# A change to a kernel

A Trainium2 kernel in raw Bass. Each change is traced through the code before it is run; then its result is given, and at the end why.

## The inputs

From the reference program:

~~~python
D_MODEL = 1024
BATCH = 1
SEQ = 512
DEPTH = 2
N_A_LAYERS = DEPTH // 2
N_B_LAYERS = DEPTH - N_A_LAYERS
D_SSM = D_MODEL
SSM_GROUP = 16
N_GROUPS = D_SSM // SSM_GROUP
STATE = 64
N_HEADS = 16
HEAD_DIM = 64
D_ATT = N_HEADS * HEAD_DIM
D_FF = 2816
CONV_W = 3
Q_BLOCK = 128
EPS = 1e-6
DT_MIN = 1e-3
DT_MAX = 1e-1
CTX_LEN = 256
GRID_W = 64
ROPE_BASE = 10000.0
GQA_HEADS = 8
GQA_KV_HEADS = 2
GQA_HEAD_DIM = 64
MLA_HEADS = 8
MLA_Q_RANK = 256
MLA_KV_RANK = 128
MLA_NOPE_DIM = 64
MLA_ROPE_DIM = 32
MLA_V_DIM = 64
ATTN_WIDTH = GQA_HEADS * GQA_HEAD_DIM + MLA_HEADS * MLA_V_DIM
ATTN_SPLITS = (GQA_HEADS * GQA_HEAD_DIM, GQA_KV_HEADS * GQA_HEAD_DIM, GQA_KV_HEADS * GQA_HEAD_DIM,
               MLA_Q_RANK, MLA_KV_RANK, MLA_ROPE_DIM, ATTN_WIDTH)
ATTN_IN = (GQA_HEADS + 2 * GQA_KV_HEADS) * GQA_HEAD_DIM + MLA_Q_RANK + MLA_KV_RANK + MLA_ROPE_DIM + ATTN_WIDTH
HY_WIDTH = D_MODEL
HY_ORDER = 2
HY_SHORT = 3
HY_BANDS = 16
HY_EMB = 1 + 2 * HY_BANDS
HY_FFN = 64
def setup_inputs(seed=0):
    out = dict(first_inputs(seed))
    for name, value in second_inputs(seed + 1).items():
        if name != "x":
            out[name + "_2"] = value
    return out
def setup_inputs(seed=0):
    import zlib
    import numpy as np
    out = dict(_drawn_inputs(seed))
    spreads = {}
    factors = {'norm_mix': 5.403,
     'norm_ffn': 2.794,
     'norm_kv': 5.363,
     'norm_final': 2.871,
     'ssm_a_re': 8.0,
     'ssm_b_re': 3.208,
     'ssm_b_im': 3.172,
     'ssm_c_re': 3.218,
     'ssm_c_im': 3.164,
     'ffn_conv_b': 8.0,
     'ctx_2': 3.129,
     'ada_b_2': 4.483,
     'norm_w_2': 4.952,
     'attn_q_norm_2': 8.0,
     'attn_k_norm_2': 8.0,
     'mla_q_norm_2': 8.0,
     'mla_kv_norm_2': 8.0,
     'hy_conv_b_2': 21.495,
     'hy_ffn_b1_2': 4.393,
     'hy_ffn_b2_2': 3.472,
     'hy_freq_2': 8.0}
    for name, (base, spread) in spreads.items():
        noise = np.random.default_rng([zlib.crc32(name.encode()), seed]).standard_normal(out[name].shape)
        drawn = base * np.exp(spread * noise) if base else spread * noise
        out[name] = __import__('jax').numpy.asarray(drawn.astype(out[name].dtype))
    for name, factor in factors.items():
        out[name] = (out[name] * factor).astype(out[name].dtype)
    return out
~~~

## The kernel

This version passes the check below. Parts that the changes do not touch are left out, as marked.

~~~python
from contextlib import ExitStack
import numpy as np
import concourse.bass as bass
from concourse import mybir
ALU = mybir.AluOpType
# ... lines 6 to 11 stand in the diff
L = 512
LC = 256
LA = LC + L
F = 2816
FT = F // P
# ... lines 17 to 19 left out
NC_ = L // CH
HEADS = 16
HD = 64
# ... lines 23 to 28 stand in the diff
PI_MID = float(np.float32(TWO_PI - 6.28125))
PI_LO = float(np.float32(TWO_PI - 6.28125 - np.float64(np.float32(TWO_PI - 6.28125))))
ROUND = 12582912.0
PI_SAFE = 3.1415925
COLS = {}
# ... lines 34 to 42 left out
def build(nc, A, out, dbg=None):
    ctx = ExitStack()
    with ctx:
        def sb(name, w):
            return ctx.enter_context(nc.sbuf_tensor(name, [P, w], F32))
# ... lines 48 to 56 stand in the diff
        rms = sb("rms", L)
        scr = sb("scr", 4 * L)
# ... lines 59 to 65 stand in the diff
            return mats[:, MATS[n] * P:(MATS[n] + 1) * P]
        def col(n, i=0, r=P):
            return cols[0:r, COLS[n] + i:COLS[n] + i + 1]
# ... lines 69 to 77 stand in the diff
            "spec_in0", "spec_in1", "spec_used", "os_ready", "yw_dve", "yw_pool", "cs_ready", "zs_ready", "z_ready", "gate2",
            "out_done", "ctx_in", "dft_in", "phase", "kpe_ready", "qkv_ready", "arg_ready", "dbg")}
        freed, filled, last_release, tile = [0] * 8, [0] * 8, [None] * 8, {}
        turn = [0]
        def take(pe, key, bank=None, n=1, release=None):
            if bank is None:
                bank = turn[0] % 8
                turn[0] += 1
            for r in {last_release[b] for b in range(bank, bank + n)} - {None}:
                pe.wait_ge(*r)
            filled[bank] += 1
            if release is None:
                freed[bank] += 1
                release = (bank_free[bank], freed[bank])
            for b in range(bank, bank + n):
                last_release[b] = release
            assert key not in tile, key
            tile[key] = (bank, filled[bank], release)
            return psum[:, bank:bank + n, :] if n > 1 else psum[:, bank, :]
        def ps(key, n=1):
            b = tile[key][0]
            return psum[:, b:b + n, :] if n > 1 else psum[:, b, :]
        def full(key):
            return bank_full[tile[key][0]], tile[key][1]
        def free(key):
            return tile[key][2]
        def fills(ins, key):
# ... lines 105 to 122 stand in the diff
        P1, P2, XS, CAO = 0, 8192, 16384, 20544
        BA = bigv(P1, 8192).rearrange("p (r g m) -> p r g m", r=2, g=GH)
# ... lines 125 to 135 left out
        PW = sq[:, 1024:1600].rearrange("p (r j g) -> p r j g", r=2, j=9)
        RTMP = sq[:, 1600:1728].rearrange("p (a r g) -> p a r g", a=2, r=2)
        A8 = sq[:, 1728:1856].rearrange("p (a r g) -> p a r g", a=2, r=2)
        CC = scr[:, 0:1024].rearrange("p (r g h) -> p r g h", r=2, g=GH)
        CT = scr[:, 1024:2048].rearrange("p (r g h) -> p r g h", r=2, g=GH)
# ... lines 141 to 151 stand in the diff
        O = bigv(16384, 4096).rearrange("p (k t) -> p k t", k=KT)
        ZW = 1280
# ... lines 154 to 159 left out
        QM = bigv(0, 4096).rearrange("p (h t) -> p h t", h=8)
# ... lines 161 to 172 left out
        KPE = Hb[:, 0:LA]
# ... lines 174 to 187 left out
        OCS = sq[:, 0:1024].rearrange("p (a n) -> p a n", a=2)
# ... lines 189 to 217 left out
        def _(pe):
            n_sq = [0]
            nh = [0]
            def norm(name):
                src, n, m, _ = norm_src(name)
                o = take(pe, ("norm", name))
                for k in range(len(src)):
                    pe.wait_ge(S["sq_ready"], n_sq[0] + 1)
                    n_sq[0] += 1
                    i = pe.matmul(o[:, 0:n], mat(m), sq[:, (k % 4) * L:(k % 4) * L + n], start=k == 0,
                                  stop=k == len(src) - 1)
                    if k < len(src) - 1:
                        i.then_inc(S["sq_used"], 1)
                fills(i, ("norm", name))
            def x_release(base, m):
                return None if base is None else (S["x_ready"], base + m + 1)
            def lin(name, w, nb, src, kts=KT, wait=None, n=L, ms=2, x_base=None):
                for p_ in range(nb):
                    s, wp = panel(pe, w[p_][:, :], kts)
                    for m in range(ms):
                        key = (name, ms * p_ + m)
                        o = take(pe, key, release=x_release(x_base, ms * p_ + m))
                        for k in range(kts):
                            if wait and p_ == 0 and m == 0:
                                wait(k)
                            i = pe.matmul(o[:, 0:n], wp[:, k, m * P:(m + 1) * P], src(k), start=k == 0,
                                          stop=k == kts - 1)
                        fills(i, key)
                    panel_done(s, full(key))
            def h_wait(k):
                pe.wait_ge(S["h_ready"], nh[0] + k + 1)
            pe.wait_ge(S["consts_in"], 32)
            norm("mix0")
            for nb in range(4):
                s, wp = panel(pe, A["ssm_w_in"][nb][:, :], KT)
                for jt in range(2):
                    key = ("u", nb, jt)
                    o = take(pe, key)
                    for jj in range(2):
                        for k in range(KT):
                            if nb == 0 and jt == 0 and jj == 0:
                                h_wait(k)
# ... lines 260 to 265 left out
            for t in range(16):
                key = ("bt", t)
                o = take(pe, key)
                if t == 0:
                    pe.wait_ge(S["ba_ready"], 1)
# ... lines 271 to 274 left out
            for t in range(8):
                key = ("U", t)
                if t == 0:
                    for nb in range(4):
                        for jt in range(2):
                            pe.wait_ge(*free(("u", nb, jt)))
# ... lines 281 to 303 left out
            for t in range(16):
                key = ("K", t)
                o = take(pe, key)
                if t == 0:
                    pe.wait_ge(S["ca_ready"], 1)
# ... lines 309 to 316 left out
            pe.wait_ge(S["t_in"], 128)
            for t in range(8):
                key = ("Y", t)
                o = take(pe, key)
                if t == 0:
                    pe.wait_ge(S["x_states"], 1)
                for g_ in range(4):
                    gi = 4 * t + g_
                    for gh in range(2):
                        h0, g = gh * 64, gh * GH + gi
                        dst = o[h0:h0 + 64, g_ * P:(g_ + 1) * P]
# ... lines 328 to 333 left out
            for m in range(8):
# ... lines 335 to 337 left out
                if m == 0:
                    for t in range(8):
                        pe.wait_ge(*free(("Y", t)))
                for jo in range(CH):
                    i = pe.transpose(o[:, jo * 64:jo * 64 + 64], YTM[h0:h0 + 64, jo, ci * P:(ci + 1) * P],
                                     mat("ident")[h0:h0 + 64, h0:h0 + 64])
                fills(i, key)
# ... lines 345 to 383 stand in the diff
                for tp in range(2):
                    key = ("v", nb, tp)
                    o = take(pe, key)
# ... lines 387 to 395 left out
            lin("q", A["attn_w_q"], 4, lambda k: H[:, k, :], wait=h_wait)
# ... lines 397 to 399 left out
            def scores(h):
                key = ("z", h)
                o = take(pe, key, bank=3 * (h % 2), n=3)
                if h == 0:
                    pe.wait_ge(S["masks_ready"], 2)
# ... lines 405 to 422 left out
            def values(h):
                if h == 0:
                    for nb in range(4):
                        for tp in range(2):
                            pe.wait_ge(*free(("v", nb, tp)))
# ... lines 428 to 448 left out
            lin("wo", A["attn_w_o"], 4, lambda k: O[:, k, :], wait=o_wait, x_base=16)
# ... lines 450 to 452 left out
            pe.wait_ge(S["h_ready"], nh[0] + 16)
            nh[0] += 16
            norm("nw0")
            pe.wait_ge(S["h_ready"], nh[0] + 8)
# ... lines 457 to 459 left out
            s, wp = panel(pe, A["in_kv"][0][:, :], KT)
# ... lines 461 to 477 left out
            s, wp = panel(pe, A["in_ckv"][0][:, :], KT, width=160)
# ... lines 479 to 495 left out
            s, wp = panel(pe, A["mla_w_uq"][0][:, :], 2, width=768)
# ... lines 497 to 503 left out
            s, wp = panel(pe, A["mla_w_ukv"][0][:, :], 1, width=1024)
# ... lines 505 to 515 left out
            for h in range(9):
                key = ("rotm", h)
                o = take(pe, key)
                if h < 8:
                    pe.wait_ge(*free(("qm", h)))
                    src = QM[64:96, h, :]
                else:
                    pe.wait_ge(*free(("kpe", 1)))
                    src = KPE[64:96, LC:LA]
# ... lines 525 to 577 left out
            lin("wo2", A["attn_w_out"], 4, lambda k: G2[:, k, :], wait=o2_wait, x_base=32)
# ... lines 579 to 585 left out
            pe.wait_ge(S["hid_one"], 1)
# ... lines 587 to 614 left out
            for w in ("z0", "z1", "z2", "zg"):
                lin(w, A["hy_in"][4 * ("z0", "z1", "z2", "zg").index(w):], 4, lambda k: H[:, k, :],
                    wait=h_wait if w == "z0" else None)
# ... lines 618 to 669 left out
            lin("wo3", A["hy_w_out"], 4, lambda k: Z0[:, k, :], wait=z_wait, x_base=40)
            norm("final2")
        @block.sync
        def _(sp):
            def put(dst, src, s):
                sp.dma_start(dst, src).then_inc(S[s], 16)
            put(X[:, :, :], A["x"][:, :, :], "x_in")
            put(mats[:, :], A["mats"][:, :], "consts_in")
            put(cols[:, :], A["cols"][:, :], "consts_in")
# ... lines 679 to 688 stand in the diff
        @block.scalar
        def _(act):
# ... lines 691 to 697 left out
            def norm(name, ready=None):
                src, n, _, d = norm_src(name)
                for k, s in enumerate(src):
                    if ready:
                        ready(k)
                    if k >= 4:
                        act.wait_ge(S["sq_used"], n_used[0] + k - 3)
                    act.activation(sq[:, (k % 4) * L:(k % 4) * L + n], s, ACT.Square).then_inc(S["sq_ready"], 1)
                n_used[0] += len(src) - 1
                act.wait_ge(*full(("norm", name)))
                frees(act.activation(rms[:, 0:n], ps(("norm", name))[:, 0:n], ACT.Sqrt, bias=eps, scale=1.0 / d),
                      ("norm", name))
# ... lines 710 to 720 left out
            act.activation(SM[:, 3, :], SM[:, 2, :], ACT.Exp).then_inc(S["ssm_par_act"], 1)
            act.wait_ge(S["arg_ready"], 1)
            act.activation(SM[:, 6, :], SM[:, 4, :], ACT.Exp).then_inc(S["ssm_par_act"], 1)
            act.activation(SM[:, 7:9, :], SM[:, 9:11, :], ACT.Sin).then_inc(S["ssm_par_act"], 1)
# ... lines 725 to 746 left out
            act.wait_ge(S["t_zero"], 1)
            act.wait_ge(S["k_diag"], 2)
            for j in range(CH):
                act.dma_start(T[16 * j:16 * j + 16, :, 16 * j:P], KA[0:16, :, 0:P - 16 * j]).then_inc(S["t_in"], 16)
            act.wait_ge(S["t_in"], 128)
            for t in range(8):
                key = ("Y", t)
                act.wait_ge(*full(key))
                frees(act.activation(YTM[:, :, 64 * t:64 * t + 64].rearrange("p j (g h) -> p g j h", g=4),
                                     ps(key).rearrange("p (g j h) -> p g j h", g=4, j=CH), ACT.Gelu_apprx_tanh), key)
            for m in range(8):
# ... lines 758 to 774 stand in the diff
                        act.wait_ge(S["silu_ready"], FT * l + m - 1)
                    act.wait_ge(*full((f"up{l}", 2 * m)))
# ... lines 777 to 785 stand in the diff
            for t in range(8):
                key = ("k", t)
                act.wait_ge(*full(key))
                step(act.activation(KZ[0:64, 2 * t, :], ps(key)[0:64, :], ACT.Copy))
# ... lines 790 to 816 left out
            n_x[0] += 8
            ffn(1)
            norm("final", ready=x_wait)
            n_x[0] += 8
            act.wait_ge(S["ctx_in"], 16)
            act.wait_ge(S["h_ready"], 48)
            norm("ctx")
            act.wait_ge(S["h_ready"], 56)
            norm("nw0")
            for t in range(4):
                evac(("qa", t), QA[:, t, :])
            evac(("ka", 0), KA2[:, 0:LC], src=ps(("ka", 0))[:, 0:LC])
            evac(("ka", 1), KA2[:, LC:LA])
            for t2 in range(2):
                evac(("va", t2), VA[:, 3 * t2:3 * t2 + 3, :].rearrange("p s n -> p (s n)"), src=ps(("va", t2))[:, 0:384])
# ... lines 832 to 858 left out
            def sm_evac(n):
# ... lines 860 to 862 left out
                evac(("pt", n), PT[:, :, qt * P:(qt + 1) * P].rearrange("p (a s) n -> p a s n", a=2),
                     src=ps(("pt", n), 2)[:, :, 0:384].rearrange("p a (s n) -> p a s n", s=3))
# ... lines 865 to 879 left out
            norm("nw1", ready=x_wait)
# ... lines 881 to 896 left out
            def z_odd(o_, hf):
                for f in range(2):
                    u = 4 * o_ + 2 * hf + f
                    if u:
                        act.wait_ge(S["cs_ready"], 2 * u)
                        act.wait_ge(*free(("sp", u - 1, 0)))
                        act.wait_ge(*free(("sp", u - 1, 2)))
                    for a, i in ((1, 0), (3, 1)):
                        evac(("sp", u, a), OCS[:, i, :])
            def z_skip(o_, hf):
                for c in range(4):
# ... lines 908 to 911 left out
                    act.activation(rms[:, 0:L] if k % 2 else sq[:, 1024:1536], Z0[:, k, :], ACT.Copy,
                                   scale=col("skip", 8 * o_ + k)).then_inc(S["zs_ready"], 1)
# ... lines 914 to 925 left out
            norm("final2", ready=x_wait)
        @block.gpsimd
        def _(pool):
            steps = [0]
            def step(i):
                i.then_inc(S["pool_step"], 1)
                steps[0] += 1
            def own():
                pool.wait_ge(S["pool_step"], steps[0])
            pool.wait_ge(S["ssm_in"], 48)
            pool.wait_ge(S["pw_ready"], 1)
# ... lines 937 to 951 left out
            pool.dma_start(scr[0:16, 0:64], A["ssm_d"][:, :]).then_inc(S["d_in"], 16)
            pool.sem_inc(S["ca_ready"], 1)
            pool.wait_ge(*full(("bt", 15)))
            pool.memset(bigv(P1, 8192), 0.0).then_inc(S["t_zero"], 1)
            pool.wait_ge(S["d_in"], 16)
            dg = CT[0:16, :, :, :].rearrange("p r g h -> p (r g) h")
            pool.tensor_tensor(dg, mat("ident")[0:16, 0:16].rearrange("p (a h) -> p a h", a=1).broadcast_to([16, G, GS]),
                               scr[0:16, 0:64].rearrange("p (g a) -> p g a", a=1).broadcast_to([16, G, GS]), ALU.mult) \
                .then_inc(S["k_diag"], 1)
            for t in range(16):
# ... lines 962 to 978 stand in the diff
            pool.dma_start(XC[:, :, :], A["ctx"][:, :, :]).then_inc(S["ctx_in"], 16)
            pool.dma_start(ROPE[:, :, :], A["rope"][:, :, :]).then_inc(S["rope_in"], 16)
# ... lines 981 to 991 left out
            pool.dma_start(small[0:64, 0:128], A["hy_w12"][:, :]).then_inc(S["hid_in"], 16)
            pool.dma_start(EMB[0:33, :], A["emb"][:, :]).then_inc(S["hid_in"], 16)
            pool.dma_start(W3[0:65, :], A["hy_w3"][:, :]).then_inc(S["hid_in"], 16)
            pool.dma_start(DFT[:, :], A["dft"][:, :]).then_inc(S["dft_in"], 16)
            pool.dma_start(DEC[:, :, :], A["decay"][:, :, :]).then_inc(S["dec_in"], 16)
            pool.memset(HID[64:65, 1, :], 1.0).then_inc(S["hid_one"], 1)
# ... lines 998 to 1016 left out
            for u in range(8):
# ... lines 1018 to 1028 left out
                pool.wait_ge(*free(("sp", u, 0)))
                pool.wait_ge(*free(("sp", u, 2)))
# ... lines 1031 to 1043 left out
        def _(dve):
# ... lines 1045 to 1050 left out
            TT, TS, STT = dve.tensor_tensor, dve.tensor_scalar, dve.scalar_tensor_tensor
            def inv_rms(name):
                _, n, _, _ = norm_src(name)
                dve.wait_ge(*free(("norm", name)))
                step(dve.reciprocal(rms[:, 0:n], rms[:, 0:n]))
                own()
                return rms[:, 0:n]
            def norm(name, gain, dst, shift=None, sig="h_ready"):
                src, n, _, _ = norm_src(name)
                r = inv_rms(name)
                for k, s in enumerate(src):
                    if shift is None:
                        STT(dst(k), s if not name == "mix0" else s_perm(s), gain(k), r if not name == "mix0" else s_perm(r),
                            ALU.mult, ALU.mult).then_inc(S[sig], 1)
                    else:
                        step(STT(dst(k), s, gain(k), r, ALU.mult, ALU.mult))
                if shift is not None:
                    own()
                    for k in range(len(src)):
                        TS(dst(k), dst(k), shift(k), None, ALU.add).then_inc(S[sig], 1)
# ... lines 1071 to 1077 left out
            dve.tensor_copy(masks[:, 0, :], mat("ident")).then_inc(S["masks_ready"], 1)
            dve.tensor_copy(masks[:, 1, :], mat("later")).then_inc(S["masks_ready"], 1)
            src, n, _, _ = norm_src("mix0")
            r = inv_rms("mix0")
            for k in range(KT):
# ... lines 1083 to 1089 left out
                i.then_inc(S["h_ready"], 1)
# ... lines 1091 to 1093 left out
            dve.wait_ge(S["ssm_par_act"], 1)
# ... lines 1095 to 1118 left out
            dve.wait_ge(S["ssm_par_act"], 3)
# ... lines 1120 to 1128 left out
            for w in (1, 2, 4):
                lo = slice(1, 1 + w)
                hi = slice(1 + w, 1 + 2 * w)
# ... lines 1132 to 1139 left out
            dve.sem_inc(S["pw_ready"], 1)
# ... lines 1141 to 1179 left out
            dve.sem_inc(S["ba_ready"], 1)
# ... lines 1181 to 1193 left out
            dve.sem_inc(S["x_states"], 1)
# ... lines 1195 to 1197 left out
            for m in range(8):
# ... lines 1199 to 1204 left out
                TT(X[:, m, :], X[:, m, :], t, ALU.add).then_inc(S["x_ready"], 1)
            def add_x(name, gatecol=None):
                for m in range(8):
                    key = (name, m)
                    dve.wait_ge(*full(key))
# ... lines 1210 to 1246 stand in the diff
                    bv = cols[:, COLS[f"adab{l}"]:COLS[f"adab{l}"] + 24].rearrange("p (m a) -> p m a", a=1) \
                        .broadcast_to([P, 24, n])
                    nv = cols[:, COLS[f"nw{l}"]:COLS[f"nw{l}"] + 8].rearrange("p (m a) -> p m a", a=1) \
                        .broadcast_to([P, 8, n])
                    step(TT(av[:, :, 0:n], av[:, :, 0:n], bv, ALU.add))
                    own()
                    step(TS(av[:, 8:16, 0:n], av[:, 8:16, 0:n], 1.0, None, ALU.add))
# ... lines 1254 to 1266 stand in the diff
                    dve.wait_ge(S["conv_base"], FT * l + m + 1)
                    dve.wait_ge(*full(key))
                    step(STT(g[:, 1:L], z[:, 0:L - 1], col(f"conv{l}", FT + m), g[:, 1:L], ALU.mult, ALU.add))
                    own()
# ... lines 1271 to 1284 stand in the diff
                for tp in range(2):
                    key = ("v", nb, tp)
                    dve.wait_ge(*full(key))
                    frees(dve.tensor_copy(VT[:, 2 * tp:2 * tp + 2, nb * 256:nb * 256 + 256],
                                          ps(key).rearrange("p (s n) -> p s n", s=2)), key)
            norm("mix1", lambda k: col("mix1", k), lambda k: H[:, k, :])
            for h in range(HEADS + 2):
                if h < HEADS:
# ... lines 1293 to 1296 left out
                    STT(SP[h % 2], z, 0.0, LN_[h % 2], ALU.max, ALU.add).then_inc(S["sp_raw"], 1)
                if h >= 3 and h % 2 == 1:
                    key = ("o", (h - 3) // 2)
                    dve.wait_ge(*full(key))
                    frees(dve.tensor_copy(O[:, (h - 3) // 2, :], ps(key)), key)
            add_x("wo")
            ffn(1)
            norm("final", lambda k: col("final", k), lambda k: X[:, k, :])
            dve.wait_ge(S["h_ready"], 48)
            norm("ctx", lambda k: adac(0, 1, k, 1), lambda k: HA[:, k, 0:LC], shift=lambda k: adac(0, 0, k, 1))
            norm("nw0", lambda k: adac(0, 1, k), lambda k: HA[:, k, LC:LA], shift=lambda k: adac(0, 0, k))
            outs = {"kc": [KA2[:, 0:LC]], "kl": [KA2[:, LC:LA]], "cq": [CQ[:, 0, :], CQ[:, 1, :]], "cc": [CKV[:, 0:LC]],
                    "cl": [CKV[:, LC:LA]]}
            gains = {"q": "qn", "kc": "kn", "kl": "kn", "cq": "mq", "cc": "mkv", "cl": "mkv"}
# ... lines 1311 to 1348 left out
            def sm_max(n):
# ... lines 1350 to 1355 left out
                TS(small[:, 576 + n % 4:577 + n % 4], mx, -sm_scale(n), None, ALU.mult).then_inc(S["neg_max"], 1)
            def sm_norm(n):
# ... lines 1358 to 1364 left out
                TS(PR[n % 3], PR[n % 3], r_, None, ALU.mult).then_inc(S["p_ready"], 1)
# ... lines 1366 to 1380 left out
            for i_ in range(2):
                dve.wait_ge(*full(("hid", i_)))
# ... lines 1383 to 1386 left out
                dve.wait_ge(*free(("hid", i_)))
# ... lines 1388 to 1396 left out
                TS(a, a, PI_SAFE, -PI_SAFE, ALU.min, ALU.max).then_inc(S["arg_ready"], 1)
            dve.wait_ge(S["dec_in"], 16)
            for u in range(4):
# ... lines 1400 to 1416 left out
                for t in range(4):
                    TT(FE[:, 0, t, :], FR[:, 0, t, 0:512], FR[:, 1, t, 0:512], ALU.add).then_inc(S["evod"], 1)
                    TT(FE[:, 1, t, :], FR[:, 0, t, 0:512], FR[:, 1, t, 0:512], ALU.subtract).then_inc(S["evod"], 1)
# ... lines 1420 to 1464 left out
            def z_product(o_, hf):
                for f in range(2):
# ... lines 1467 to 1475 left out
                    oc, os_ = OCS[:, 0, :], OCS[:, 1, :]
# ... lines 1477 to 1479 left out
                    TT(CS[:, 1, 0:512], ps(ks[2]), os_, ALU.add).then_inc(cs_, 1)
# ... lines 1481 to 1495 left out
                    TT(YW[:, f, 1, :], PD[:, 0:512], PD[:, 512:1024], ALU.subtract).then_inc(S["yw_dve"], 1)
# ... lines 1497 to 1519 left out
def _panels(w, width=256):
    r, c = w.shape
    return w.reshape(r // P, P, c // width, width).transpose(2, 1, 0, 3).reshape(c // width, P, r // P * width)
# ... lines 1523 to 1579 left out
def layouts(i):
# ... lines 1581 to 1584 left out
    def ssm(v):
        v = v.reshape(2, GH, ST, -1)
        return v.transpose(0, 2, 1, 3).reshape(P, GH, -1)
    dt = np.repeat(g("ssm_log_dt")[0][:, None], ST, axis=1)
    a["ssm_a"] = np.stack([ssm(g("ssm_a_re")[0])[:, :, 0], ssm(g("ssm_a_im")[0])[:, :, 0], ssm(dt)[:, :, 0]], axis=1)
    a["ssm_b"] = np.stack([ssm(g("ssm_b_re")[0]), ssm(g("ssm_b_im")[0])], axis=1)
# ... lines 1591 to 1604 stand in the diff
    a["attn_w_o"] = _panels(g("attn_w_o")[0])
    win = g("attn_w_in_2")[0]
    heads = np.arange(512).reshape(2, 4, 64).transpose(1, 0, 2).reshape(-1)
    a["in_q"] = _panels(win[:, heads])
# ... lines 1609 to 1653 left out
~~~

## The check

Each version is built for the chip and then run in the instruction-level simulator with its race detector on. The run must end, and the outputs must be finite and agree with the reference within bounds. A version can fail by a data race, a semaphore race, a deadlock, NaN or inf, wrong values, a read of memory that it has not written, or a refusal by the build. The simulator fills memory that was never written with NaN and refuses most reads of bytes that still belong to an earlier tile. The race detector takes semaphore waits and drains, with what follows from them, as order. Queue order serves between TensorE's matmuls and transposes, except in the row-tile case below; on another engine it does not order a compute instruction's write after an earlier compute instruction's read, whatever the distance. It also counts as data races, when nothing orders them, two engines on one PSUM bank and 32-partition quadrant, reads included; two matmuls from different row tiles of one tiling mode into one bank and quadrant; and two Pool instructions in which different Q7 cores both read or both write the same 16 partitions, the cores being counted from each operand's start partition. A wait on an engine's compute instruction covers its earlier compute instructions. Most reads of SBUF or PSUM bytes last written under another tensor's name are refused, padding included.

## Change 1, to the kernel above

~~~diff
--- before.py
+++ after.py
@@ -6,6 +6,7 @@
 ACT = mybir.ActivationFunctionType
 AX = mybir.AxisListType
 F32 = mybir.dt.float32
+F32R = mybir.dt.float32r
 P = 128
 D = 1024
 KT = D // P
@@ -23,6 +24,9 @@
 EPS = 1e-6
 PANEL = 8 * 256
 SLOTS = 4
+HALF = KT * P
+HALVES = 2 * FT + 3 * KT
+BIG = 29760
 FB = L // 2
 TWO_PI = 2.0 * np.pi
 PI_HI = float(np.float32(6.28125))
@@ -48,9 +52,6 @@
         def sem(name):
             return ctx.enter_context(nc.semaphore(name))
         X = sb("X", KT * L)[:, :].rearrange("p (k t) -> p k t", k=KT)
-        Hb = sb("Hb", KT * L)
-        H = Hb[:, :].rearrange("p (k t) -> p k t", k=KT)
-        ring = sb("ring", SLOTS * PANEL)
         mats = sb("mats", len(MATS) * P)
         cols = sb("cols", NCOLS)
         sq = sb("sq", 4 * L)
@@ -59,7 +60,17 @@
         ada = sb("ada", 2 * 48)
         small = sb("small", 640)
         masks = ctx.enter_context(nc.sbuf_tensor("masks", [P, 2, P], mybir.dt.bfloat16))
-        big = sb("big", 29760)
+        with nc.sbuf_tensor("Hb", [P, KT * L], F32) as Hb, nc.sbuf_tensor("ring", [P, SLOTS * PANEL], F32) as ring, \
+                nc.sbuf_tensor("big", [P, BIG], F32) as big:
+            pass
+        with nc.sbuf_tensor("h_hi", [P, KT * L], F32R) as h_hi, nc.sbuf_tensor("raw", [P, 4 * HALF], F32) as raw, \
+                nc.sbuf_tensor("h_lo", [P, KT * L], F32R) as h_lo, nc.sbuf_tensor("f_hi", [P, FT * L], F32R) as f_hi, \
+                nc.sbuf_tensor("f_lo", [P, FT * L], F32R) as f_lo, nc.sbuf_tensor("w_hi", [P, 2 * HALF], F32R) as w_hi, \
+                nc.sbuf_tensor("w_lo", [P, 2 * HALF], F32R) as w_lo, \
+                nc.sbuf_tensor("ffn_buf", [P, BIG - 2 * FT * L - 4 * HALF], F32) as ffn_buf:
+            pass
+        ctx.enter_context(nc.sbuf_tensor("rest", [P, KT * L + SLOTS * PANEL + BIG], F32))
+        H = Hb[:, :].rearrange("p (k t) -> p k t", k=KT)
         psum = ctx.enter_context(nc.psum_tensor("psum", [P, 8, 512], F32))
         spec = nc.dram_tensor("spec", [2, 2, 2, P, 2048], F32, kind="Internal").ap()
         def mat(n):
@@ -69,9 +80,10 @@
         bank_full = [sem(f"bank_full{b}") for b in range(8)]
         bank_free = [sem(f"bank_free{b}") for b in range(8)]
         slot_full = [sem(f"slot_full{s}") for s in range(SLOTS)]
+        raw_full = [sem(f"raw_full{s}") for s in range(4)]
         S = {n: sem(n) for n in (
             "consts_in", "x_in", "ssm_in", "sq_ready", "sq_used", "h_ready", "x_ready", "dve_step", "act_step",
-            "pool_step", "ssm_par_act", "ba_ready", "pw_ready", "hid_one", "d_in", "ada_in0", "ada_in1", "ada_in2", "ada_step", "ada_sums", "masks_ready", "ca_ready", "bt_ready", "x_states", "k_diag", "t_zero", "t_in",
+            "pool_step", "ssm_par_act", "ba_ready", "pw_ready", "hid_one", "d_in", "ada_in0", "ada_in1", "w_hi", "w_lo", "w_read", "h_raw", "h_hi", "h_lo", "gated", "gate_hi", "ada_step", "ada_sums", "masks_ready", "ca_ready", "bt_ready", "x_states", "k_diag", "t_zero", "t_in",
             "panel_read", "conv_base", "silu_ready", "kz_zero", "ln_ready", "sp_raw", "sp_ready", "cum_done",
             "w_ready", "pv_done", "s_lat", "ada_ready", "rope_in", "roped", "rot_used", "km_ready", "neg_max",
             "p_raw", "p_ready", "pt_used", "hid_in", "hid_ready", "dec_in", "absr", "abs_used", "abs_sum", "evod", "inv_ready", "spec_out",
@@ -105,18 +117,37 @@
             ins.then_inc(bank_full[tile[key][0]], 1)
         def frees(ins, key):
             ins.then_inc(bank_free[tile[key][0]], 1)
-        loads, occupant, loaded = [], [None] * SLOTS, [0] * SLOTS
+        loads, occupant, loaded, ring_turn = [], [[] for _ in range(SLOTS)], [0] * SLOTS, [0]
         def panel(pe, src, kts, width=256):
-            s = len(loads) % SLOTS
-            loads.append([src, s, kts * width, occupant[s]])
-            occupant[s] = None
+            s = ring_turn[0] % SLOTS
+            ring_turn[0] += 1
+            loads.append([src, ring[:, s * PANEL:s * PANEL + kts * width], slot_full[s], occupant[s]])
             loaded[s] += 16
             pe.wait_ge(slot_full[s], loaded[s])
             return s, ring[:, s * PANEL:s * PANEL + kts * width].rearrange("p (k n) -> p k n", k=kts)
         def panel_done(s, after):
-            occupant[s] = after
+            occupant[s] = [after]
+        raw_loads, half_read, raw_after = [], [], [None] * 4
+        def half_panel(pe, src, kts):
+            n = len(half_read)
+            after = raw_after[n % 4] if n % (HALVES) < 4 else [(S["w_lo"], n - 3)]
+            loads.append([src, raw[:, (n % 4) * HALF:(n % 4) * HALF + kts * P], raw_full[n % 4], after])
+            pe.wait_ge(S["w_lo"], n + 1)
+            at = (n % 2) * HALF
+            return [w[:, at:at + kts * P].rearrange("p (k n) -> p k n", k=kts) for w in (w_hi, w_lo)]
+        def enter_ffn():
+            for i in range(4):
+                raw_after[i] = occupant[i // 2]
+        def leave_ffn(h_read):
+            n = len(half_read)
+            occupant[0] = occupant[1] = [(S["w_lo"], n)]
+            occupant[2] = occupant[3] = [h_read]
+            ring_turn[0] = 0
         def sm_scale(n):
             return (HD ** -0.5) if n < 32 else 96 ** -0.5
+        def half_cols(n):
+            q = n % HALVES - 2 * FT
+            return (FT - 2 * KT) * P if q >= 0 and q % 3 == 2 else HALF
         block = ctx.enter_context(nc.Block())
         def bigv(at, w):
             return big[:, at:at + w]
@@ -141,11 +172,12 @@
         BRAW = bigv(P2, 1024).rearrange("p (r g h) -> p r g h", r=2, g=GH)
         BTMP = bigv(P2 + 1024, 1024).rearrange("p (r g h) -> p r g h", r=2, g=GH)
         SM = small[:, :].rearrange("p (a g) -> p a g", g=32)
-        FA = bigv(0, FT * L).rearrange("p (k t) -> p k t", k=FT)
-        CONVG = bigv(FT * L, 2 * L).rearrange("p (k t) -> p k t", k=2)
-        ADW = [bigv(13312 + PANEL * i, PANEL).rearrange("p (k n) -> p k n", k=KT) for i in range(3)]
-        ADS = [bigv(13312 + 3 * PANEL + 3072 * i, 3072) for i in range(3)]
-        SILU = bigv(FT * L + 2 * L, 2 * L).rearrange("p (k t) -> p k t", k=2)
+        HHI, HLO = (h[:, :].rearrange("p (k t) -> p k t", k=KT) for h in (h_hi, h_lo))
+        FHI, FLO = (f[:, :].rearrange("p (k t) -> p k t", k=FT) for f in (f_hi, f_lo))
+        CONVG = ffn_buf[:, 0:2 * L].rearrange("p (k t) -> p k t", k=2)
+        SILU = ffn_buf[:, 2 * L:4 * L].rearrange("p (k t) -> p k t", k=2)
+        ADW = [v.rearrange("p (k n) -> p k n", k=KT) for v in (ffn_buf[:, 4 * L:4 * L + HALF], sq[:, 0:HALF])]
+        ADS = sq[:, HALF:HALF + 4 * 2 * P].rearrange("p (s v n) -> p s v n", s=4, v=2)
         KZ = bigv(0, 8192).rearrange("p (h t) -> p h t", h=HEADS)
         VT = bigv(8192, 4096).rearrange("p (s n) -> p s n", s=4)
         Q = bigv(12288, 4096).rearrange("p (k t) -> p k t", k=KT)
@@ -345,39 +377,62 @@
             def yt_wait(k):
                 pe.wait_ge(*free(("YT", k)))
             lin("glu", A["ssm_w_glu"], 8, lambda k: YT[:, k, :], wait=yt_wait)
+            def ada_turn(j):
+                key = ("ada", j)
+                o = take(pe, key)
+                pe.wait_ge(S["ada_sums"], j + 1)
+                for v in range(1 + (j < 24)):
+                    i = pe.transpose(o[:, v * P:(v + 1) * P], ADS[:, j % 4, v, :], mat("ident"))
+                fills(i, key)
             def ffn(l):
                 norm(f"ffn{l}")
-                lin(f"up{l}", A[f"ffn_w_up{l}"], FT, lambda k: H[:, k, :], wait=h_wait)
-                nh[0] += 8
-                for nb in range(4):
-                    keys = [(f"down{l}", 2 * nb + m) for m in range(2)]
-                    os_ = [take(pe, k_, release=x_release(8 + 16 * l, k_[1])) for k_ in keys]
+                enter_ffn()
+                for t in range(2 * FT):
+                    key = (f"up{l}", t)
+                    o = take(pe, key)
+                    hi, lo = half_panel(pe, A[f"ffn_w_up{l}"][t][:, :], KT)
+                    for k in range(KT):
+                        if t == 0:
+                            pe.wait_ge(S["h_hi"], KT * l + k + 1)
+                        pe.matmul(o, hi[:, k, :], HHI[:, k, :], start=k == 0, stop=False)
+                        pe.matmul(o, lo[:, k, :], HHI[:, k, :], start=False, stop=False)
+                    for k in range(KT):
+                        if t == 0:
+                            pe.wait_ge(S["h_lo"], KT * l + k + 1)
+                        i = pe.matmul(o, hi[:, k, :], HLO[:, k, :], start=False, stop=k == KT - 1)
+                    fills(i, key)
+                    half_read.append(full(key))
+                    if l == 0 and t >= 3 and t % 2:
+                        ada_turn(t - 3)
+                        ada_turn(t - 2)
+                if l == 0:
+                    ada_turn(42)
+                    ada_turn(43)
+                for m in range(KT):
+                    key = (f"down{l}", m)
+                    o = take(pe, key, release=x_release(8 + 16 * l, m))
                     for kc in range(3):
-                        kn = min(8, FT - 8 * kc)
-                        s, wp = panel(pe, A[f"ffn_w_down{l}"][nb][:, kc * PANEL:kc * PANEL + kn * 256], kn)
-                        for m in range(2):
-                            for k in range(kn):
-                                kk = 8 * kc + k
-                                if nb == 0 and m == 0:
-                                    pe.wait_ge(*free((f"up{l}", 2 * kk + 1)))
-                                i = pe.matmul(os_[m], wp[:, k, m * P:(m + 1) * P], FA[:, kk, :], start=kk == 0,
-                                              stop=kk == FT - 1)
-                            if kc == 2:
-                                fills(i, keys[m])
+                        kn = min(KT, FT - KT * kc)
+                        hi, lo = half_panel(pe, A[f"ffn_w_down{l}"][m][:, kc * HALF:kc * HALF + kn * P], kn)
+                        for k in range(kn):
+                            kk = KT * kc + k
+                            if m == 0:
+                                pe.wait_ge(S["gated"], FT * l + kk + 1)
+                            pe.matmul(o, hi[:, k, :], FHI[:, kk, :], start=kk == 0, stop=False)
+                            pe.matmul(o, lo[:, k, :], FHI[:, kk, :], start=False, stop=False)
+                            i = pe.matmul(o, hi[:, k, :], FLO[:, kk, :], start=False, stop=kk == FT - 1)
                         if kc < 2:
-                            i.then_inc(S["panel_read"], 1)
-                        panel_done(s, (S["panel_read"], 8 * l + 2 * nb + kc + 1) if kc < 2 else full(keys[1]))
+                            i.then_inc(S["w_read"], 1)
+                            half_read.append((S["w_read"], 16 * l + 2 * m + kc + 1))
+                        else:
+                            fills(i, key)
+                            half_read.append(full(key))
+                    if l == 0 and m < 2:
+                        ada_turn(44 + 2 * m)
+                        ada_turn(45 + 2 * m)
+                leave_ffn(full((f"up{l}", 2 * FT - 1)))
             ffn(0)
             norm("kv")
-            pe.wait_ge(S["ada_sums"], 36)
-            for i_ in range(3):
-                for t in range(6):
-                    key = ("ada", i_, t)
-                    o = take(pe, key)
-                    for q in range(4):
-                        i = pe.transpose(o[:, q * P:(q + 1) * P], ADS[i_][:, (4 * t + q) * P:(4 * t + q + 1) * P],
-                                         mat("ident"))
-                    fills(i, key)
             lin("k", A["kv_k"], 4, lambda k: H[:, k, :], wait=h_wait)
             for nb in range(4):
                 s, wp = panel(pe, A["kv_v"][nb][:, :], KT)
@@ -679,10 +734,10 @@
             put(SM[:, 0:3, :], A["ssm_a"][:, :, :], "ssm_in")
             put(BRAW[:, :, :, :], A["ssm_b"][:, :, :, :], "ssm_in")
             put(CC[:, :, :, :], A["ssm_c"][:, :, :, :], "ssm_in")
-            for src, s, w, after in loads:
-                if after is not None:
-                    sp.wait_ge(*after)
-                sp.dma_start(ring[:, s * PANEL:s * PANEL + w], src).then_inc(slot_full[s], 16)
+            for src, dst, landed, after in loads:
+                for w in after:
+                    sp.wait_ge(*w)
+                sp.dma_start(dst, src).then_inc(landed, 16)
             sp.wait_ge(S["out_done"], 8)
             put(out[:, :, :], X[:, :, :], "phase")
             sp.wait_ge(S["phase"], 16)
@@ -758,17 +813,36 @@
                 key = ("YT", m)
                 evac(key, YT[:, m, :].rearrange("p (c j) -> p j c", j=CH),
                      src=ps(key).rearrange("p (j c) -> p j c", j=CH))
+            def split_hi(n):
+                act.wait_ge(raw_full[n % 4], 16 * (n // 4 + 1))
+                if n % HALVES == 0:
+                    act.wait_ge(*full(("Y", 7) if n == 0 else ("o", 7)))
+                if n >= 2:
+                    act.wait_ge(*half_read[n - 2])
+                w = half_cols(n)
+                act.activation(w_hi[:, (n % 2) * HALF:(n % 2) * HALF + w], raw[:, (n % 4) * HALF:(n % 4) * HALF + w],
+                               ACT.Copy).then_inc(S["w_hi"], 1)
             for m in range(8):
+                if m == 7:
+                    split_hi(0)
+                    split_hi(1)
                 if m >= 2:
                     act.wait_ge(*free(("glu", 2 * (m - 2))))
                 evac(("glu", 2 * m + 1), scr[:, (m % 2) * L:(m % 2 + 1) * L], func=ACT.Sigmoid)
             def ffn(l):
+                n0 = HALVES * l
+                if l:
+                    split_hi(n0)
+                    split_hi(n0 + 1)
                 norm(f"ffn{l}", ready=x_wait)
                 n_x[0] += 8
+                for k in range(KT):
+                    act.wait_ge(S["h_raw"], KT * l + k + 1)
+                    act.activation(HHI[:, k, :], scr[:, (k % 4) * L:(k % 4 + 1) * L], ACT.Copy).then_inc(S["h_hi"], 1)
                 def silu(m):
                     act.wait_ge(*free((f"up{l}", 2 * m)))
                     if m >= 2:
-                        act.wait_ge(*free((f"up{l}", 2 * (m - 2) + 1)))
+                        act.wait_ge(S["gated"], FT * l + m - 1)
                     act.activation(SILU[:, m % 2, :], CONVG[:, m % 2, :], ACT.Silu).then_inc(S["silu_ready"], 1)
                 for m in range(FT):
                     if m >= 2:
@@ -777,9 +851,13 @@
                     act.activation(CONVG[:, m % 2, :], ps((f"up{l}", 2 * m)), ACT.Identity,
                                    bias=col(f"conv{l}", 3 * FT + m), scale=col(f"conv{l}", 2 * FT + m)) \
                         .then_inc(S["conv_base"], 1)
+                    split_hi(n0 + 2 * m + 2)
                     if m >= 1:
                         silu(m - 1)
+                    split_hi(n0 + 2 * m + 3)
                 silu(FT - 1)
+                for n in range(n0 + 2 * FT + 2, n0 + HALVES):
+                    split_hi(n)
             ffn(0)
             norm("kv", ready=x_wait)
             act.wait_ge(S["kz_zero"], 1)
@@ -962,17 +1040,26 @@
                 pool.wait_ge(*free(("K", t)))
             pool.wait_ge(S["k_diag"], 1)
             pool.tensor_tensor(KA[0:16, :, 0:16], KA[0:16, :, 0:16], dg, ALU.add).then_inc(S["k_diag"], 1)
-            for m in range(16):
-                pool.wait_ge(*full(("glu", m)))
-            for n in range(24):
-                if n >= 3:
-                    q = n - 3
-                    pool.wait_ge(S["ada_sums"], 2 * q + 2 if q < 12 else 24 + q - 12 + 1)
-                pool.dma_start(bigv(13312 + PANEL * (n % 3), PANEL), A[f"ada_w{n // 12}"][n % 12][:, :]) \
-                    .then_inc(S[f"ada_in{n % 3}"], 16)
+            def split_lo(n):
+                pool.wait_ge(S["w_hi"], n + 1)
+                w, at = half_cols(n), (n % 2) * HALF
+                pool.tensor_tensor(w_lo[:, at:at + w], raw[:, (n % 4) * HALF:(n % 4) * HALF + w],
+                                   w_hi[:, at:at + w].bitcast(F32), ALU.subtract).then_inc(S["w_lo"], 1)
+            for n in range(HALVES):
+                split_lo(n)
+                j = n - 2
+                if 0 <= j < 48:
+                    if j == 1:
+                        pool.wait_ge(*free(("norm", "ffn0")))
+                    if j >= 2:
+                        pool.wait_ge(S["ada_sums"], j - 1)
+                    pool.dma_start(ADW[j % 2], A[f"ada_w{j // 24}"][j % 24][:, :].rearrange("p (k n) -> p k n", k=KT)) \
+                        .then_inc(S[f"ada_in{j % 2}"], 16)
             for m in range(8):
                 pool.wait_ge(*full(("down0", m)))
             pool.memset(bigv(0, 8192), 0.0).then_inc(S["kz_zero"], 1)
+            for n in range(HALVES, 2 * HALVES):
+                split_lo(n)
             pool.wait_ge(S["x_ready"], 32)
             for m in range(8):
                 pool.wait_ge(*full(("down1", m)))
@@ -1210,37 +1297,36 @@
                     i = TT(X[:, m, :], ps(key), X[:, m, :], ALU.add) if gatecol is None else \
                         STT(X[:, m, :], ps(key), gatecol(m), X[:, m, :], ALU.mult, ALU.add)
                     i.then_inc(S["x_ready"], 1)
-            ADA = [(0, 0), (0, 1), (1, 0)]
             used = [0]
-            def ada_panel(n):
-                l, p_ = n // 12, n % 12
-                if n == 0:
+            def ada_sum(j):
+                if j == 0:
                     dve.wait_ge(S["s_lat"], 1)
-                dve.wait_ge(S[f"ada_in{n % 3}"], 16 * (n // 3 + 1))
+                if j >= 4:
+                    dve.wait_ge(*full(("ada", j - 4)))
+                dve.wait_ge(S[f"ada_in{j % 2}"], 16 * (j // 2 + 1))
+                nv = 1 + (j < 24)
                 for k in range(KT):
-                    for v in range(2 - l):
-                        acc = ADS[2 * l + v][:, p_ * 256:p_ * 256 + 256]
+                    for v in range(nv):
+                        acc = ADS[:, j % 4, v, :]
                         sv = small[:, 616 + 2 * k + v:617 + 2 * k + v]
                         if k:
-                            dve.wait_ge(S["ada_step"], used[0] - (1 if l == 0 and (k < KT - 1 or v == 0) else 0))
-                            i = STT(acc, ADW[n % 3][:, k, :], sv, acc, ALU.mult, ALU.add)
+                            dve.wait_ge(S["ada_step"], used[0] - (nv - 1))
+                            i = STT(acc, ADW[j % 2][:, k, :], sv, acc, ALU.mult, ALU.add)
                         else:
-                            i = TS(acc, ADW[n % 3][:, k, :], sv, None, ALU.mult)
-                        if k < KT - 1:
+                            i = TS(acc, ADW[j % 2][:, k, :], sv, None, ALU.mult)
+                        if k == KT - 1 and v == nv - 1:
+                            i.then_inc(S["ada_sums"], 1)
+                        else:
                             i.then_inc(S["ada_step"], 1)
                             used[0] += 1
-                        else:
-                            i.then_inc(S["ada_sums"], 1)
+            def ada_reduce(j):
+                l, m, nv, key = j // 24, j % 24, 1 + (j < 24), ("ada", j)
+                dve.wait_ge(*full(key))
+                av = ada[:, 48 * l + 2 * m:48 * l + 2 * m + nv]
+                frees(dve.tensor_reduce(av, ps(key)[:, 0:nv * P].rearrange("p (v n) -> p v n", v=nv), AX.X, ALU.add), key)
             def ada_finish():
-                for i_, (l, v) in enumerate(ADA):
-                    for t in range(6):
-                        key = ("ada", i_, t)
-                        dve.wait_ge(*full(key))
-                        av = ada[:, 48 * l:48 * l + 48].rearrange("p (m c) -> p c m", c=2)[:, v, 4 * t:4 * t + 4]
-                        frees(dve.tensor_reduce(av, ps(key).rearrange("p (q n) -> p q n", q=4), AX.X, ALU.add), key)
-                for i_, (l, v) in enumerate(ADA):
-                    for t in range(6):
-                        dve.wait_ge(*free(("ada", i_, t)))
+                for j in range(48):
+                    dve.wait_ge(*free(("ada", j)))
                 for l in range(2):
                     n = 2 - l
                     av = ada[:, 48 * l:48 * l + 48].rearrange("p (m c) -> p m c", c=2)
@@ -1254,13 +1340,30 @@
                     own()
                     step(TT(av[:, 8:16, 0:n], av[:, 8:16, 0:n], nv, ALU.mult))
                     own()
-            def ffn(l, beside=None):
-                norm(f"ffn{l}", lambda k: col(f"ffn{l}", k), lambda k: H[:, k, :])
+            def ffn(l):
+                r = inv_rms(f"ffn{l}")
+                def split_h(k):
+                    dve.wait_ge(S["h_hi"], KT * l + k + 1)
+                    TT(HLO[:, k, :], scr[:, (k % 4) * L:(k % 4 + 1) * L], HHI[:, k, :].bitcast(F32), ALU.subtract) \
+                        .then_inc(S["h_lo"], 1)
+                for k in range(KT):
+                    if k >= 4:
+                        dve.wait_ge(S["h_lo"], KT * l + k - 3)
+                    STT(scr[:, (k % 4) * L:(k % 4 + 1) * L], X[:, k, :], col(f"ffn{l}", k), r, ALU.mult, ALU.mult) \
+                        .then_inc(S["h_raw"], 1)
+                    if k >= 1:
+                        split_h(k - 1)
+                split_h(KT - 1)
                 def gate(m):
                     dve.wait_ge(S["silu_ready"], FT * l + m + 1)
                     key = (f"up{l}", 2 * m + 1)
                     dve.wait_ge(*full(key))
-                    frees(TT(FA[:, m, :], ps(key), SILU[:, m % 2, :], ALU.mult), key)
+                    g = SILU[:, m % 2, :]
+                    frees(TT(g, ps(key), g, ALU.mult), key)
+                    dve.wait_ge(*free(key))
+                    dve.tensor_copy(FHI[:, m, :], g).then_inc(S["gate_hi"], 1)
+                    dve.wait_ge(S["gate_hi"], FT * l + m + 1)
+                    TT(FLO[:, m, :], g, FHI[:, m, :].bitcast(F32), ALU.subtract).then_inc(S["gated"], 1)
                 for m in range(FT):
                     key = (f"up{l}", 2 * m)
                     g, z = CONVG[:, m % 2, :], ps(key)
@@ -1271,14 +1374,20 @@
                     frees(STT(g[:, 2:L], z[:, 0:L - 2], col(f"conv{l}", m), g[:, 2:L], ALU.mult, ALU.add), key)
                     if m >= 1:
                         gate(m - 1)
-                    if beside is not None:
-                        beside(m)
+                    if l == 0:
+                        for j in (2 * m, 2 * m + 1):
+                            if j >= 4:
+                                ada_reduce(j - 4)
+                            ada_sum(j)
                 gate(FT - 1)
-                if beside is not None:
-                    for n in range(FT, 24):
-                        beside(n)
+                if l == 0:
+                    for j in range(2 * FT, 48):
+                        ada_reduce(j - 4)
+                        ada_sum(j)
+                    for j in range(44, 48):
+                        ada_reduce(j)
                 add_x(f"down{l}")
-            ffn(0, ada_panel)
+            ffn(0)
             norm("kv", lambda k: col("kv", k), lambda k: H[:, k, :])
             ada_finish()
             for nb in range(4):
@@ -1591,14 +1700,14 @@
     a["ssm_c"] = np.stack([ssm(g(n)[0].transpose(0, 2, 1)) for n in ("ssm_c_re", "ssm_c_im")], axis=1)
     a["ssm_d"] = g("ssm_d")[0].T
     a["ssm_w_in"] = _panels(g("ssm_w_in")[0])
-    def paired(w):
+    def paired(w, width=256):
         r, c = w.shape
-        return _panels(w.reshape(r, 2, c // 256, P).transpose(0, 2, 1, 3).reshape(r, c))
+        return _panels(w.reshape(r, 2, c // 256, P).transpose(0, 2, 1, 3).reshape(r, c), width)
     a["ssm_w_glu"] = paired(g("ssm_w_glu")[0])
     for l in range(2):
-        a[f"ffn_w_up{l}"] = paired(g("ffn_w_up")[l])
-        a[f"ffn_w_down{l}"] = _panels(g("ffn_w_down")[l])
-        a[f"ada_w{l}"] = _panels(g("ada_w_2")[l])
+        a[f"ffn_w_up{l}"] = paired(g("ffn_w_up")[l], P)
+        a[f"ffn_w_down{l}"] = _panels(g("ffn_w_down")[l], P)
+        a[f"ada_w{l}"] = _panels(g("ada_w_2")[l], P)
     a["kv_k"] = _panels(g("kv_w")[:, :D])
     a["kv_v"] = _panels(g("kv_w")[:, D:])
     a["attn_w_q"] = _panels(g("attn_w_q")[0])
~~~

### Trace

1. Hunks in order.
   - Constants: `F32R`, `HALF`=1024, `HALVES`=2·22+3·8=68, `BIG`=29760.
   - SBUF: `Hb`, `ring`, `big` share bytes with `h_hi`, `raw`, `h_lo`, `f_hi`, `f_lo`, `w_hi`, `w_lo`, `ffn_buf`; `rest` reserves them.
   - Semaphores: `raw_full`, `w_hi`, `w_lo`, `w_read`, `h_raw`, `h_hi`, `h_lo`, `gated`, `gate_hi` are new; `ada_in2` goes.
   - Loader: `occupant` becomes a list of waits, and `half_panel`, `enter_ffn`, `leave_ffn` appear.
   - Views: `CONVG` and `SILU` move to `ffn_buf`; `ADW` goes to `ffn_buf` and `sq`, `ADS` to `sq`.
   - PE: `ffn` uses three products per tile with `ada_turn` between; the old ada transposes go.
   - SP: destination and semaphore are taken per load.
   - ACT: `split_hi`, and `HHI` from `scr`.
   - Pool: `split_lo`, and ada DMAs per 128 columns.
   - DVE: `ada_sum`/`ada_reduce`; `ffn` no longer calls `norm(...)`; `gate` splits its result.
   - Host: up, down and ada panels become 128 wide.

2. Overlay. Old words: 4096+8192+29760=42048. New: 4096+4096+4096+11264+11264+2048+2048+3136=42048, equal to `rest`. `raw` lies on ring slots 0 and 1, `h_lo` on slots 2 and 3, `f_hi` on big 0:11264, `f_lo` on 11264:22528, `w_hi` from 22528, `w_lo` from 24576, `ffn_buf` from 26624. `ADW[0]` ends at word 3072 of 3136 and `ADS` at 2048 of `sq`'s 2048. All fit.

3. Does a raw slot get overwritten early? Loads 0 and 1 wait for `occupant[0]`, loads 2 and 3 for `occupant[1]`. Load n≥4 waits `(S["w_lo"], n - 3)`, meaning `split_lo(n-4)` is done, and that waited for `split_hi(n-4)`. Load 68 has 68%4=0 and again takes `raw_after`. On leaving, slots 0 and 1 wait `w_lo` 68; slots 2 and 3 wait for `up` 43, the last reader of `HLO`. Closed.

4. `w_hi` and `w_lo` have two halves. `split_hi(n)` waits `half_read[n-2]`; `split_lo(n)` waits `w_hi` n+1; PE waits `w_lo` n+1. One append follows each `half_panel`: 44+24=68. The short third down panel holds 6·128=768 columns, and `half_cols` gives (22-16)·128=768 for q%3==2. What lived at big 22528 before the first split is in left-out views; the lines printed wait for `("Y", 7)` or `("o", 7)`.

5. Does `scr` race in the norm split? STT writes slot k%4 and increments `h_raw`; ACT reads it and increments `h_hi`; `split_h` waits `h_hi`. Write k=4 waits `h_lo` ≥ 1, so both readers of slot 0 are finished. k=7 waits 4, covering slot 3. For l=1 the counts are offset by 8. The earlier sigmoid reads precede `x_ready`, which ACT's norm waits on before DVE passes `inv_rms`. Closed.

6. Gate: `TT(g, ps(key), g)` frees the bank, DVE waits that free, copies into `FHI`, waits `gate_hi`, then forms `FLO` and increments `gated`. `silu(m)` waits `gated` ≥ FT·l+m-1, so gate m-2 has finished with that `SILU` half. PE waits `gated` ≥ FT·l+kk+1 before reading. Closed.

7. Do the ada turns cycle? PE after t=3 wants `ada_sums` 2, made in DVE trip 0. After t=2m+1 it wants sums up to 2m-1, DVE trip m-1; that trip needs `gate(m-2)` and reduces 2m-6, 2m-5, whose transposes came at t=2m-3. Bank turns: `up` 4 and 5 take banks 0 and 1, `ada` 2 and 3 take 2 and 3, `up` 8 takes 0 from `up` 4, `ada` 6 takes 2 from `ada` 2, reduced in trip 3. Pool before DMA j waits `ada_sums` j-1, i.e. sum j-2, two behind. At the end `ada_turn(44)` and `(45)` follow down tile 0; their DMAs follow `split_lo(46)` and `(47)`, needing only reads of halves 44 and 45 inside that tile. The turns 46 and 47 follow down tile 1 in the same way. No cycle.

8. `ada_step`: with nv=2, each STT waits used-1, which includes the previous write of the same accumulator; with nv=1 it waits used. An `ADS` slot is reused after `full(("ada", j - 4))`. `ADW[1]` in `sq` is first loaded after `free(("norm", "ffn0"))`. `norm("kv")` rewrites `sq` only after `x_ready` from `add_x`, which follows `ada_reduce(47)`. Closed.

9. Are the operands legal? ACT, Pool and DVE write F32R in SBUF; Pool touches no PSUM. Subtractions read the high part as F32 of the same tensor, so names agree. Matmuls have F32R on both sides. The Trainium skill does not restrict this beyond noting that fp32r loads its own weights with the matmul (its TensorEngine list forbids only a separate load).

10. Which increments went with the removed `norm(f"ffn{l}", ...)` on DVE? Its default was `sig="h_ready"`, eight increments per call, sixteen in all. The new `ffn` increments `h_raw` and `h_lo`, ACT increments `h_hi`; none raises `h_ready`. Inside PE's `ffn` the `nh[0] += 8` was removed too, so PE's relative counts stay consistent.

11. Are there absolute waits on `h_ready`? Yes, unchanged: DVE has `dve.wait_ge(S["h_ready"], 48)` between `norm("final", ...)` and `norm("ctx", ...)`; ACT has 48 before `norm("ctx")` and 56 before `norm("nw0")`.
   - Before: mix0 8, ffn0 16, kv 24, mix1 32, ffn1 40, final 48.
   - After: mix0 8, kv 16, mix1 24, final 32.

12. Can anything else bring 48? The next printed increments are DVE's own `norm("ctx")`, after its wait, with `nw0` after that. Some mix0 lines are left out, but its trip ends in `i.then_inc(S["h_ready"], 1)` over KT trips, and PE's old relative count (40 before `nh[0] + 16`, giving 56) agrees with exactly six norms up to 48 plus ctx. So DVE stands at 32 waiting for 48. ACT also waits for 48 before it can square `ctx`. PE, in its new count 24+16=40, waits for ctx's eight, which never come. The output DMA waits `out_done`, so the run cannot end.

13. Ranking: steps 2 to 9 leave no race or refusal in the printed lines; the residual doubt is the unseen prior use of big 22528 and up. The stuck `h_ready` count is certain on every schedule, reached after the second FFN and the final norm of the first part. The forecast is a hang, with DVE and ACT waiting on `h_ready` ≥ 48 while only 32 increments exist.

Verdict before the run: it deadlocks (chance of passing: 3 in 100).

### Result

The version deadlocked.

~~~text
DeadlockException: Deadlock detected!
simulate(): machine quiescent with 49 timeline(s) still parked — deadlock:
  core 0 I-11069: parked on SemWait { wait: SyncWait { sync_type: semaphore, id: 106, ant_name: Some("bank_full6"), wait_mode: sem_ge_imm, wait_value: Some(41), wait_reg: None }, receive_overhead_ns: 8 }
  core 0 I-14123: parked on SemWait { wait: SyncWait { sync_type: semaphore, id: 129, ant_name: Some("h_ready"), wait_mode: sem_ge_imm, wait_value: Some(48), wait_reg: None }, receive_overhead_ns: 11 }
  core 0 I-5750: parked on SemWait { wait: SyncWait { sync_type: semaphore, id: 127, ant_name: Some("sq_ready"), wait_mode: sem_ge_imm, wait_value: Some(49), wait_reg: None }, receive_overhead_ns: 29 }
  core 0 I-8424: parked on SemWait { wait: SyncWait { sync_type: semaphore, id: 101, ant_name: Some("bank_full1"), wait_mode: sem_ge_imm, wait_value: Some(36), wait_reg: None }, receive_overhead_ns: 0 }
[cut]
~~~

## Trying a fix

Steps 10 to 12 found this fault. The message shows `h_ready` parked at 48, which step 11's total of 32 never reaches, and `sq_ready` parked at 49, the first `ctx` square after six norms of eight. A repair must supply the sixteen lost increments. Renumbering the printed waits would leave any left-out absolute wait behind.

~~~diff
--- before.py
+++ after.py
@@ -387,4 +387,5 @@
             def ffn(l):
                 norm(f"ffn{l}")
+                nh[0] += 8
                 enter_ffn()
                 for t in range(2 * FT):
@@ -838,5 +839,5 @@
                 n_x[0] += 8
                 for k in range(KT):
-                    act.wait_ge(S["h_raw"], KT * l + k + 1)
+                    act.wait_ge(S["h_ready"], KT + 3 * KT * l + k + 1)
                     act.activation(HHI[:, k, :], scr[:, (k % 4) * L:(k % 4 + 1) * L], ACT.Copy).then_inc(S["h_hi"], 1)
                 def silu(m):
@@ -1351,5 +1352,5 @@
                         dve.wait_ge(S["h_lo"], KT * l + k - 3)
                     STT(scr[:, (k % 4) * L:(k % 4 + 1) * L], X[:, k, :], col(f"ffn{l}", k), r, ALU.mult, ALU.mult) \
-                        .then_inc(S["h_raw"], 1)
+                        .then_inc(S["h_ready"], 1)
                     if k >= 1:
                         split_h(k - 1)
~~~

The two feed-forward norms now raise `h_ready` to 16 and to 40, where ACT waits from 9 and from 33, and `final` reaches 48 again. PE's `nh` regains its sixteen, so its relative waits match. The risk is a second fault behind the hang: the later phases have not run with the overlaid tensors, and a left-out user of `panel_read` would miss its sixteen old increments. Passing is more likely than not. Chance of passing: 72 in 100.

The patched version passed the check.

The pass confirms the recounted `h_ready` totals, though the patched version was not run on a chip. The patch cures the fault: the lost increments are real again, and no extra order is added. The three-product FFN stays whole. It gives up only the separate `h_raw` count, whose semaphore now stands idle. "A repair must supply the sixteen lost increments" was too strict: the three printed literal waits, with any left-out ones, are another place to mend. No left-out user of `panel_read` showed itself.

## Why change 1 failed

The deciding rule is in the code: a wait for at least a count ends only if enough increments can come without passing that wait. Before the change the default `sig="h_ready"` of DVE's `norm(f"ffn{l}", ...)` kept the literal counts true. A chip would hang too, since the hang page of the Trainium skill names unsatisfiable semaphore waits as a cause.

The trace in hindsight. The forecast was right. Steps 10 to 12 decided it: the lost increments and the short count hold on recount.

One detail of step 12 is false: "PE, in its new count 24+16=40, waits for ctx's eight". The message shows a wait on `sq_ready`, which only PE's `norm` is printed to make, so PE likely stands earlier, at the first square of the ctx norm, before it reaches that `h_ready` wait.

Step 4 and step 13 left the earlier use of the bytes from big word 22528 open, because the views are left out. The patched version changes only how `h_ready` is counted and passes, so the checker finds no fault there. The same pass shows no fault in the overlay, the weight split or the ada turns of steps 2 to 9; only the semaphore between DVE's scaled rows and ACT's copy differs from what step 5 traced.

To carry over. When a change replaces a helper that raises a shared semaphore, search all engines for waits on it by a literal count, and either restore the increments or lower the literals. Relative counters such as `nh[0]` may be adjusted while the literals are forgotten.
